# A change to a kernel

A Trainium2 kernel in raw Bass. Each change is traced through the code before it is run; then its result is given, and at the end why.

## The inputs

From the reference program:

~~~python
D_MODEL = 1024
BATCH = 1
SEQ = 512
DEPTH = 2
HEAD_DIM = 64
DSW_GROUPS = ((128, 1), (512, 4), (2048, 16))
DSW_HEADS_PER_GROUP = 4
DSW_HEADS = DSW_HEADS_PER_GROUP * len(DSW_GROUPS)
SB_HEADS = D_MODEL // (4 * HEAD_DIM)
W_A = DSW_HEADS * HEAD_DIM
W_B = SB_HEADS * HEAD_DIM
OUT_A = DSW_HEADS_PER_GROUP * HEAD_DIM
OUT_B = W_B
N_IN = 3 * W_A + 3 * W_B + 2 * D_MODEL
BLOCK = 128
D_FF = 2816
CONV_WIDTH = 3
RMS_EPS = 1e-6
N_MEM = 256
EPS = 1e-6
SC_WIDTH = D_MODEL // 2
SC_GROUPS = 8
CONV_K = 3
POOL_WIDTH = D_MODEL // 2
POOL_WINDOWS = (2, 4, 8, 16)
POOL_GROUP = POOL_WIDTH // len(POOL_WINDOWS)
EVEN_IN = 3 * SC_WIDTH + POOL_WIDTH
EVEN_MIX = SC_WIDTH + POOL_WIDTH
ML_HEADS = 4
ML_HEAD_DIM = 128
ML_WIDTH = ML_HEADS * ML_HEAD_DIM
ML_CHUNK = 64
MLA_HEADS = 8
QK_NOPE = 64
QK_ROPE = 32
V_DIM = 64
Q_LORA = 384
KV_LORA = 256
MLA_WIDTH = MLA_HEADS * V_DIM
Q_BLOCK = 128
ROPE_THETA = 10000.0
ODD_SPLIT = tuple(int(v) for v in np.cumsum(ODD_SIZES)[:-1])
def setup_inputs(seed=0):
    out = dict(first_inputs(seed))
    for name, value in second_inputs(seed + 1).items():
        if name != "x":
            out[name + "_2"] = value
    return out
def setup_inputs(seed=0):
    import zlib
    import numpy as np
    out = dict(_drawn_inputs(seed))
    spreads = {}
    factors = {'b_gate': 8.0,
     'conv_b': 4.266,
     'norm_xattn_g_2': 8.0,
     'mem_norm_g_2': 5.883,
     'od_q_norm_g_2': 8.0,
     'od_kv_norm_g_2': 8.0,
     'od_ml_norm_g_2': 3.228}
    for name, (base, spread) in spreads.items():
        noise = np.random.default_rng([zlib.crc32(name.encode()), seed]).standard_normal(out[name].shape)
        drawn = base * np.exp(spread * noise) if base else spread * noise
        out[name] = __import__('jax').numpy.asarray(drawn.astype(out[name].dtype))
    for name, factor in factors.items():
        out[name] = (out[name] * factor).astype(out[name].dtype)
    return out
~~~

## The kernel

This version passes the check below. Parts that the changes do not touch are left out, as marked.

~~~python
from contextlib import ExitStack
import numpy as np
import concourse.bass as bass
from concourse import mybir
F32 = mybir.dt.float32
F32R = mybir.dt.float32r
I32 = mybir.dt.int32
ALU = mybir.AluOpType
ACT = mybir.ActivationFunctionType
LOG_EXP = "natural_log_exp_and_others"
AX_X = mybir.AxisListType.X
P = 128
S = 512
D = 1024
KT = D // P
# ... lines 16 to 106 left out
def chunk_starts():
    sizes = []
    for l in range(DEPTH):
        sizes += [(f"qk{l}", 8), (f"v{l}", 4), (f"gate{l}", 8), (f"br{l}", 2), (f"wo{l}", 4)]
# ... lines 111 to 126 left out
def block_program(nc, dram, out):
# ... lines 128 to 136 left out
    with ExitStack() as ctx:
# ... lines 138 to 155 left out
        h_hi = sb("h_hi", [P, KT, S], F32R)
        h_lo = sb("h_lo", [P, KT, S], F32R)
        stage = sb("stage", [P, 2, HALF])
        w_hi = sb("w_hi", [P, 2, 2 * HALF], F32R)
        w_lo = sb("w_lo", [P, 2, 2 * HALF], F32R)
        ident = const[:, C_IDENT:C_IDENT + P]
        ones = const[:, C_ONES:C_ONES + P]
        tri = const[:, C_TRI:C_TRI + P]
        later_mask = const[:, C_LATER:C_LATER + P]
        bias = const[:, C_BIAS:].rearrange("p (h n c) -> p h n c", h=SLOTS, n=PLANES)
        with ExitStack() as scope:
            x_tok = sb("x_tok", [P, TT, D], scope=scope)
            rows = sb("rows", [P, len(VEC_ROWS), P], scope=scope)
        with ExitStack() as scope:
            qk_a = sb("qk_a", [P, 12, S], scope=scope)
            qk_b = sb("qk_b", [P, 4, S], scope=scope)
            v_a = sb("v_a", [P, TT, GROUPS * SLOTS // 2, 3, HD], scope=scope)
            v_b = sb("v_b", [P, TT, W_B], scope=scope)
            gate = sb("gate", [P, 2 * KT, S], scope=scope)
            prob = sb("prob", [P, PLANES, S], scope=scope)
            top = sb("top", [P, GROUPS, S], scope=scope)
            top_all = sb("top_all", [P, S], scope=scope)
            row_max = sb("row_max", [P, 16], scope=scope)
        with ExitStack() as scope:
            o_hi = sb("o_hi", [P, 4, S], F32R, scope=scope)
            o_lo = sb("o_lo", [P, 4, S], F32R, scope=scope)
        with ExitStack() as scope:
            hid_hi = sb("hid_hi", [P, 12, S], F32R, scope=scope)
            hid_lo = sb("hid_lo", [P, 12, S], F32R, scope=scope)
            conv = sb("conv", [P, 2, S], scope=scope)
            acted = sb("acted", [P, 2, S], scope=scope)
            hid = sb("hid", [P, 2, S], scope=scope)
            square = sb("square", [P, 2, S], scope=scope)
            normed = sb("normed", [P, 2, S], scope=scope)
            square_sum = sb("square_sum", [P, S], scope=scope)
            side_rstd = sb("side_rstd", [P, S], scope=scope)
        pads = []
        def lay(*items):
            made, at = [], 0
            with ExitStack() as scope:
                for kib, name, shape, dt in items:
                    if kib * 256 > at:
                        pads.append(sb(f"gap{len(pads)}", [P, kib * 256 - at], scope=scope))
                        at = kib * 256
                    made.append(sb(name, [P, *shape], dt, scope=scope))
                    at += int(np.prod(shape))
            return made
        g_c, gated, pooled, y_hi, y, window, pool_w, y_lo = lay(
            (8, "g_c", [4, S], F32), (16, "gated", [4, S], F32),
            (24, "pooled", [4, S], F32), (32, "y_hi", [KT, S], F32R),
            (48, "y", [2, S], F32), (52, "window", [2, S], F32), (56, "pool_w", [4, P], F32),
            (72, "y_lo", [KT, S], F32R))
        hp_hi, hp_lo = lay((72, "hp_hi", [KT, S], F32R), (88, "hp_lo", [KT, S], F32R))
        mem_square, mem_hi, mem_lo, k_x, v_x, q_x, x_prob, x_turned, mem_tok = lay(
            (8, "mem_square", [N_MEM // P, D], F32),
            (16, "mem_hi", [KT, N_MEM], F32R), (24, "mem_lo", [KT, N_MEM], F32R),
            (32, "k_x", [4, N_MEM], F32), (36, "v_x", [N_MEM // P, S], F32), (40, "q_x", [4, S], F32),
            (72, "x_prob", [2, 4 * N_MEM], F32), (80, "x_turned", [2, 2 * S], F32),
            (96, "mem_tok", [N_MEM // P, D], F32))
        xo_hi, xo_lo = lay((0, "xo_hi", [4, S], F32R), (8, "xo_lo", [4, S], F32R))
        (cq_hi, cq_lo, ckv_hi, ckv_lo, k_rope, cos, sin, latent, g_i, g_f, g_sum, g_top, g_one, a_col,
         ml_w, ml_sw, ml_diag, ml_0, ml_1, ml_2, ml_3, ml_floor, q_m, k_m, v_ml, sig_o) = lay(
            (0, "cq_hi", [3, S], F32R), (6, "cq_lo", [3, S], F32R), (12, "ckv_hi", [2, S], F32R),
            (16, "ckv_lo", [2, S], F32R), (20, "k_rope", [S], F32), (22, "cos", [S], F32), (24, "sin", [S], F32),
            (26, "latent", [5, S], F32), (36, "g_i", [S], F32), (38, "g_f", [S], F32), (40, "g_sum", [S], F32),
            (42, "g_top", [S], F32), (44, "g_one", [S], F32), (46, "a_col", [16], F32),
            (47, "ml_w", [1280], F32), (52, "ml_sw", [1280], F32), (57, "ml_diag", [S], F32),
            (60, "ml_0", [S], F32), (62, "ml_1", [S], F32), (64, "ml_2", [S], F32), (66, "ml_3", [S], F32),
            (68, "ml_floor", [2, S], F32),
            (72, "q_m", [4, S], F32), (80, "k_m", [4, S], F32), (88, "v_ml", [TT, S], F32),
            (96, "sig_o", [4, S], F32))
        q_h, v_h, m_prob, m_turned, k_h, rotated = lay(
            (26, "q_h", [MLA_HEADS, S], F32), (42, "v_h", [TT, S], F32), (50, "m_prob", [2, 1280], F32),
            (60, "m_turned", [2, 1280], F32), (72, "k_h", [MLA_HEADS, S], F32), (88, "rotated", [MLA_HEADS, S], F32))
        pos, angle, turns, rest, rest_abs = lay(
            (47, "pos", [S], I32), (49, "angle", [S], F32), (51, "turns", [S], F32), (53, "rest", [S], F32),
            (55, "rest_abs", [S], F32))
        RR = slice(NOPE, QK_DIM)
        branch_in = normed
        square_f, sum_f = lay((72, "square_f", [2, S], F32), (76, "sum_f", [S], F32))
        with ExitStack() as scope:
            x_out = sb("x_out", [P, TT, D], scope=scope)
        o_b = v_a[:, :, :, :, :].rearrange("p t a b c -> p (t a b c)")[:, 0:2 * S].rearrange("p (n c) -> p n c", n=2)
        merged = prob
        o_a = qk_a[:, 2:4, :]
        ST = [0, S, 2 * S - P, 3 * S - 3 * P]
        ST_N = [S - P * kb for kb in range(TT)]
        prob_flat = prob[:, :, :].rearrange("p n c -> p (n c)")
        log_ones = (v_a[:, :, :, :, :].rearrange("p t a b c -> p (t a b c)")[:, 2 * S:2 * S + 1280], prob_flat[:, 0:1280])
        log_sig = top[:, :, :].rearrange("p n c -> p (n c)")[:, 0:1280]
        log_stay = qk_a[:, 8:11, :].rearrange("p n c -> p (n c)")[:, 0:1280]
        landed = [sem("part0_landed"), sem("part1_landed")]
        w_hi_done, w_lo_done = sem("w_hi_done"), sem("w_lo_done")
        w_used = sem("w_used")
        m_free = sem("m_free")
        tokens_landed, inputs_landed, bias_landed = sem("tokens_landed"), sem("inputs_landed"), sem("bias_landed")
        turned, turned_out = sem("turned"), sem("turned_out")
        ones_set, consts_set = sem("ones_set"), sem("consts_set")
        square_done, square_added, spread_done, root_done, rstd_done = (
            sem("square_done"), sem("square_added"), sem("spread_done"), sem("root_done"), sem("rstd_done"))
# ... lines 256 to 269 left out
        br_full, br_free, merged_done, mg_hi_done, mg_lo_done = (
            sem("br_full"), sem("br_free"), sem("merged_done"), sem("mg_hi_done"), sem("mg_lo_done"))
# ... lines 272 to 317 left out
        def result(kind, h):
            if kind == "mla":
                lo = (h % 2) * HD
                return h_hi[lo:lo + HD, 4 + h // 2, :], h_lo[lo:lo + HD, 4 + h // 2, :], slice(lo, lo + HD)
# ... lines 322 to 355 left out
        def _(sp):
# ... lines 357 to 402 left out
            for l in range(DEPTH):
# ... lines 404 to 422 left out
                c0 = start[f"wo{l}"][0]
# ... lines 424 to 498 left out
        def _(pe):
# ... lines 500 to 512 left out
            def operand(hi, lo, n=S):
                def at(k):
                    return hi[:, k, 0:n], lo[:, k, 0:n]
                return at
            hidden = operand(hid_hi, hid_lo)
            normal = operand(h_hi, h_lo)
# ... lines 519 to 521 left out
            def two_tiles(c, s, rhs, k, widths=(P, P), n=S):
                chunk_in(c)
                for m in range(2):
                    last = product(M[2 * s + m][0:widths[m], 0:n], weight(s, m, widths[m]), rhs, k)
                last.then_inc(w_used, 1)
# ... lines 527 to 550 left out
            def first_tiles(c, s, rhs, split, n=S, order=range(KT)):
                chunk_in(c)
                for j, k in enumerate(order):
                    pe.wait_ge(split[0], split[1] + j + 1)
                    b_hi, b_lo = rhs(k)
                    for m in range(2):
                        bank = M[2 * s + m][:, 0:n]
                        a_hi, a_lo = weight(s, m)(k)
                        pe.matmul(bank, a_hi, b_hi, start=(j == 0), stop=False)
                        pe.matmul(bank, a_hi, b_lo, start=False, stop=False)
                        last = pe.matmul(bank, a_lo, b_hi, start=False, stop=(j == KT - 1))
                last.then_inc(w_used, 1)
            def normed_tiles(name, n_norm):
                c0, n = start[name]
                first_tiles(c0, 0, normal, tiles_of(n_norm))
                norm(n_norm)
                two_tiles(c0 + 1, 1, normal, KT)
                with pe.Fori(1, n // 2) as i:
                    for s in range(2):
                        two_tiles(i * 2 + (c0 + s), s, normal, KT)
            def feed_forward(l, n_norm):
                for half, (f0, n) in enumerate(HALVES):
# ... lines 573 to 575 left out
                    else:
                        with pe.Fori(0, n // 2) as i:
                            for s in range(2):
                                two_tiles(i * 2 + (c0 + s), s, normal, KT)
# ... lines 580 to 674 left out
            def gate_tile(l, j, m, k0=0, k1=KT):
# ... lines 676 to 678 left out
                last = product(M[2 * (c % 2) + m][:, :], weight(c % 2, m), normal, KT, k0, k1)
# ... lines 680 to 688 left out
                last.then_inc(turned, 1)
            pe.wait_ge(inputs_landed, 16 * INPUTS)
            pe.wait_ge(turned_out, KT - 2)
            for g, (at, n) in enumerate(VEC_ROWS):
                last = pe.transpose(A[1][:, at:at + n], rows[0:n, g, :], ident[0:n, 0:n])
            last.then_inc(turned, 1)
            for l in range(DEPTH):
                if l == 0:
                    pe.wait_ge(turned_out, KT + 1)
                normed_tiles(f"qk{l}", 2 * l)
                c0 = start[f"v{l}"][0]
                token_major(c0, 0, h_hi, h_lo, KT, TT)
                pe.wait_ge(perm_done, (l + 1) * 2 * KT)
                for g in (1, 2):
                    token_major(c0 + g, g % 2, hp_hi, hp_lo, KT, TT)
                token_major(c0 + 3, 1, h_hi, h_lo, KT, TT)
                for h in range(SLOTS):
                    mixture_head(l, h)
                for h in range(SLOTS):
                    stick_head(l, h)
                c0 = start[f"br{l}"][0]
                def branch_product(j, ab):
                    n, m = divmod(j, 4)
                    def branch(k):
                        o = ab * HALF + k * S + m * P
                        return w_hi[:, n, o:o + P], w_lo[:, n, o:o + P]
                    def mixed(k):
                        return o_hi[:, 2 * ab + k, :], o_lo[:, 2 * ab + k, :]
                    return product(M[2 * (j % 2) + ab][:, :], branch, mixed, 2)
                chunk_in(c0)
                pe.wait_ge(o_lo_done, 2 * l + 1)
                for j in range(2):
                    pe.wait_ge(br_free, l * KT + j + 1)
                    if j == 1:
                        pe.wait_ge(m_free, c0 + 2)
                    branch_product(j, 0)
                pe.wait_ge(o_lo_done, 2 * l + 2)
                for j in range(KT):
                    n, m = divmod(j, 4)
                    if j == 4:
                        pe.wait_ge(w_lo_done, 2 * (c0 + n) + 2)
                    if j >= 2:
                        pe.wait_ge(br_free, l * KT + j + 1)
                        branch_product(j, 0)
# ... lines 733 to 743 stand in the diff
                n0 = AT0[kind]
                def score(h):
                    for i in range(TT - 1, 0, -1):
                        scores(h, i, head_banks(h)[i])
                    if h >= 2:
                        pe.wait_ge(at_out, n0 + h - 1)
                    scores(h, 0, head_banks(h)[0]).then_inc(at_scores, 1)
                score(0)
                for h in range(heads):
                    if h + 1 < heads:
                        score(h + 1)
                    bank = head_banks(h)
                    pe.wait_ge(at_norm, n0 + h + 1)
                    for kt in range(key_tiles):
                        for i in range(first_q[kt] // P, TT):
                            last = pe.transpose(bank[kt][:, i * P:(i + 1) * P],
                                                prob_[:, h % 2, at[i] + kt * P:at[i] + (kt + 1) * P], ident)
                    last.then_inc(at_turned, 1)
                    pe.wait_ge(at_back, n0 + h + 1)
                    rows_ = result(kind, h)[2]
                    for kt in range(key_tiles):
                        last = pe.matmul(bank[0][rows_, first_q[kt]:], values(h, kt),
                                         turned_[:, h % 2, turned_at[kt]:turned_at[kt] + S - first_q[kt]],
                                         start=(kt == 0), stop=(kt == key_tiles - 1))
                    last.then_inc(at_pv, 1)
            def memory_beside(l, n):
                if n == 0:
                    pe.wait_ge(mem_landed, 16 * (N_MEM // P) * (l + 1))
                    for k in range(KT):
                        for t in range(N_MEM // P):
                            last = pe.transpose(memory_tile(k)[:, t * P:(t + 1) * P], mem_tok[:, t, k * P:(k + 1) * P],
                                                ident)
                        if k % 2 == 1:
                            last.then_inc(mem_turned, 1)
                if n == 1:
                    pe.wait_ge(mem_lo_done, KT * (l + 1))
                    pe.wait_ge(mem_col, l + 1)
                    for t in range(N_MEM // P):
                        last = pe.transpose(A[0][:, t * P:(t + 1) * P], side_col[:, t:t + 1].broadcast_to([P, P]), ident)
                    last.then_inc(mem_spread, 1)
            def cross_attention(l):
                c0 = start[f"xkv{l}"][0]
                n0 = AT0[f"x{l}"]
                memory = operand(mem_hi, mem_lo, N_MEM)
                for n in range(2):
                    two_tiles(c0 + n, n, memory, KT, n=N_MEM)
# ... lines 790 to 795 left out
                two_tiles(c0, 0, normal, KT)
# ... lines 797 to 816 left out
                attended = operand(xo_hi, xo_lo)
# ... lines 818 to 824 left out
                product(M[2][:, :], weight(1, 0), normal, KT)
# ... lines 826 to 828 left out
                product(M[3][:, :], weight(1, 1), normal, KT).then_inc(w_used, 1)
# ... lines 830 to 855 left out
            for n in range(8):
                if n == 0:
                    first_tiles(c0, 0, normal, tiles_of(MIX[0]))
# ... lines 859 to 861 left out
                else:
                    two_tiles(c0 + n, n % 2, normal, KT)
# ... lines 864 to 871 left out
            mixed = operand(y_hi, y_lo)
            first_tiles(c0, 0, mixed, (ev_y_lo, 0), order=Y_ORDER)
            memory_beside(0, 0)
            for n in range(1, 4):
                two_tiles(c0 + n, n % 2, mixed, KT)
# ... lines 877 to 879 left out
            first_tiles(c0, 0, normal, tiles_of(MIX[1]))
            norm(MIX[1])
            for n in range(1, 4):
                two_tiles(c0 + n, n % 2, normal, KT)
            for n in range(2):
                token_major(c0 + 4 + n, n, h_hi, h_lo, KT, TT)
            for n in range(2):
                two_tiles(c0 + 6 + n, n, normal, KT)
            c0 = start["od_lat"][0]
            for n in range(4):
                two_tiles(c0 + n, n % 2, normal, KT, widths=(P, QK_DIM) if n == 2 else (P, P))
# ... lines 891 to 933 left out
            for n in range(4):
                two_tiles(start["od_uq"][0] + n, n % 2, operand(cq_hi, cq_lo), 3, widths=(QK_DIM, QK_DIM))
            for n in range(4):
                two_tiles(start["od_ukv"][0] + n, n % 2, operand(ckv_hi, ckv_lo), 2)
# ... lines 938 to 957 left out
            for n in range(4):
                two_tiles(start["od_out"][0] + n, n % 2, normal, KT)
# ... lines 960 to 970 left out
        def _(pool):
            for l in range(DEPTH):
                pool.wait_ge(w_used, start[f"qk{l}"][0] + 3)
                for k in range(KT):
                    pool.wait_ge(h_lo_done, split_norm(2 * l) + k + 1)
                    pool.tensor_copy(as_residue(hp_hi[:, k, :], 1), by_residue(h_hi[:, k, :], 1)).then_inc(perm_done, 1)
                    pool.tensor_copy(as_residue(hp_lo[:, k, :], 1), by_residue(h_lo[:, k, :], 1)).then_inc(perm_done, 1)
        @block.scalar
        def _(act):
            def split_hi(c, s, n=HALF):
                act.wait_ge(w_used, c + 1)
                for part in range(2):
                    act.wait_ge(landed[part], c * 16 + 16)
                    act.activation(w_hi[:, s, part * HALF:part * HALF + n], stage[:, part, 0:n], ACT.Copy)\
# ... lines 985 to 997 left out
            def gained_hi(n, k, src=x, hi=h_hi, tokens=S):
                act.activation(hi[:, k, 0:tokens], src[:, k, 0:tokens], ACT.Copy, scale=gain_at(n, k)).then_inc(h_hi_done, 1)
# ... lines 1000 to 1004 left out
            def splits_and_squares(name, n_norm, n_split=None, held=False, beside=None):
                c0, n = start[name]
                per_chunk = KT // n
                n_split = n_norm if n_split is None else n_split
                def chunk(c, s, k):
                    split_hi(c + 2, s)
                    act.wait_ge(m_free, c + 3)
                    for m in range(per_chunk):
                        squared(n_norm, k + m, (s * per_chunk + m) % 2)
                        if n_norm == FINAL:
                            final_squared(k + m, (s * per_chunk + m) % 2)
                        if not held:
                            gained_hi(n_split, k + m)
                chunk(c0, 0, 0)
                if beside is not None:
                    memory_hi(beside)
                chunk(c0 + 1, 1, per_chunk)
                if beside is not None:
                    act.wait_ge(mem_spread, beside + 1)
                    act.activation(side_rstd[:, 0:N_MEM], A[0][:, 0:N_MEM], ACT.Copy).then_inc(mem_row, 1)
                if n > 4:
                    with act.Fori(1, n // 2 - 1) as i:
                        for s in range(2):
                            chunk(i * 2 + (c0 + s), s, i * (2 * per_chunk) + s * per_chunk)
                chunk(c0 + n - 2, 0, KT - 2 * per_chunk)
                chunk(c0 + n - 1, 1, KT - per_chunk)
                for k in range(KT if held else 0):
                    gained_hi(n_split, k)
            def memory_hi(l):
                for k in range(KT):
                    act.wait_ge(mem_turned, KT // 2 * l + k // 2 + 1)
                    act.activation(mem_hi[:, k, :], memory_tile(k), ACT.Copy, scale=col("mem_norm_g_2", l * KT + k))\
# ... lines 1037 to 1065 left out
            def norm(n, hi):
                before = normed_tiles_before(n)
                norm_rows(n, side_rstd)
                for k in range(NORMS[n][0]):
                    act.wait_ge(normed_done, before + k + 1)
                    act.activation(hi[:, k, :], normed[:, k % 2, :], ACT.Copy).then_inc(h_hi_done, 1)
            def feed_forward(l, kind, next_norm):
                for half, (f0, n) in enumerate(HALVES):
                    c0 = start[f"up{l}{half}"][0]
                    u0 = up_counts(l, half)
                    with act.Fori(0, n // 2) as i:
                        for s in range(2):
# ... lines 1078 to 1091 left out
                            act.activation(hid_hi[:, i * 2 + s, :], hid[:, s, :], ACT.Copy).then_inc(hid_hi_done, 1)
                    if half == 0:
                        splits(f"down{l}{half}")
                    elif sum(start[f"down{l}{half}"]) < chunks:
                        act.preload_act_table_set(LOG_EXP)
                        splits_and_squares(f"down{l}{half}", next_norm, MIX[0] if next_norm == FINAL else None)
# ... lines 1098 to 1118 left out
            def mixture_head(l, h):
# ... lines 1120 to 1125 left out
                for g in range(GROUPS):
                    act.activation(nat(top[:, g, :], g), over(A[g][:, :], g), ACT.Copy).then_inc(max_copied, 1)
                if h:
                    gate_split(l, h - 1)
                for plane in range(PLANES):
                    act.wait_ge(turned_plane, PLANES * n + plane + 1)
                    skip = P if plane == 1 else 0
                    act.activation(prob[:, plane, skip:], A[plane][:, skip:], ACT.Copy).then_inc(plane_back, 1)
# ... lines 1134 to 1140 left out
                act.wait_ge(den_step, n + 1)
                act.activation(top[lo:lo + HD, 1, :], top[lo:lo + HD, 1, :], ACT.Exp, scale=-1.0)\
                   .then_inc(den_done, 1)
            def stick_head(l, h):
                n = l * SLOTS + h
                log_one = log_ones[h % 2]
                act.wait_ge(z_done, n + 1)
                if h >= 2:
                    act.wait_ge(st_pv, n - 1)
                for bank, at, width in ((A[0], 0, S), (A[1], S, S - P), (A[2], 2 * S - P, S - P)):
                    act.activation(log_one[:, at:at + width], bank[:, 0:width], ACT.Abs, scale=HD ** -0.5)\
                       .then_inc(st_act, 1)
                act.wait_ge(st_act, 4 * n + 3)
                act.activation(log_one, log_one, ACT.Exp, scale=-1.0).then_inc(st_act, 1)
                act.wait_ge(st_act, 4 * n + 4)
                act.activation(log_one, log_one, ACT.Ln, bias=1.0).then_inc(log_done, 1)
                gate_split(l, SLOTS + h - 1)
                gate_sigmoid(l, SLOTS + h - 1)
                act.wait_ge(st_arg, n + 1)
                act.activation(log_one, log_sig, ACT.Exp).then_inc(st_exp, 1)
            split_hi(0, 0)
            split_hi(1, 1)
            act.preload_act_table_set(LOG_EXP)
            for k in range(KT):
                act.wait_ge(turned_out, k + 1)
                squared(0, k, k % 2)
            act.wait_ge(consts_set, 3)
            for k in range(KT):
                gained_hi(0, k)
            for l in range(DEPTH):
                norm_rows(2 * l)
                norm_columns(2 * l, rstd_col, 2 * TT)
                for stage_name in (f"qk{l}", f"v{l}"):
                    splits(stage_name)
                for h in range(SLOTS):
                    mixture_head(l, h)
                for h in range(SLOTS):
                    stick_head(l, h)
                    if h == 0:
                        act.wait_ge(o_done, (l + 1) * SLOTS)
                        act.activation(o_hi[:, 0:2, :], o_a[:, :, :], ACT.Copy).then_inc(o_hi_done, 1)
                act.wait_ge(a_free, (l + 1) * SLOTS)
                act.activation(o_hi[:, 2:4, :], o_b[:, :, :], ACT.Copy).then_inc(o_hi_done, 1)
                gate_split(l, 2 * SLOTS - 1)
                gate_sigmoid(l, 2 * SLOTS - 1)
# ... lines 1186 to 1195 stand in the diff
            def attend(kind):
                heads, key_tiles, widths, at, turned_at, first_q, prob_, turned_, scale = attention(kind)
                n0 = AT0[kind]
                def exps(h):
                    act.wait_ge(at_max, n0 + h + 1)
                    for i in range(TT):
                        last = act.activation(prob_[:, h % 2, at[i]:at[i] + widths[i]],
                                              head_banks(h)[i][:, 0:widths[i]], ACT.Exp,
                                              bias=neg_max[:, 4 * (h % 2) + i:4 * (h % 2) + i + 1], scale=scale,
                                              accum_out=soft_den[:, 4 * (h % 2) + i:4 * (h % 2) + i + 1])
                    last.then_inc(at_exp, 1)
                exps(0)
                for h in range(heads):
                    act.wait_ge(at_turned, n0 + h + 1)
                    for kt in range(key_tiles):
                        last = act.activation(turned_[:, h % 2, turned_at[kt]:turned_at[kt] + S - first_q[kt]],
                                              head_banks(h)[kt][:, first_q[kt]:], ACT.Copy)
                    last.then_inc(at_back, 1)
                    if h + 1 < heads:
                        exps(h + 1)
                    act.wait_ge(at_pv, n0 + h + 1)
                    hi, _, rows_ = result(kind, h)
                    act.activation(hi, head_banks(h)[0][rows_, :], ACT.Copy).then_inc(at_hi, 1)
            def straight_splits(name):
                c0, n = start[name]
                for c in range(c0, c0 + n):
                    split_after(c, c % 2)
            def cross_attention(l):
                n0 = AT0[f"x{l}"]
                c0 = start[f"xkv{l}"][0]
                split_after(c0, 0)
                split_after(c0 + 1, 1)
                norm_rows(XATTN[l])
                split_after(c0 + 2, 0)
                split_after(c0 + 3, 1)
                c0 = start[f"xq{l}"][0]
                split_after(c0, 0)
                def exps(h):
                    act.wait_ge(at_max, n0 + h + 1)
                    for i in range(TT):
                        j = 4 * (h % 2) + i
                        last = act.activation(x_prob[:, h % 2, i * N_MEM:(i + 1) * N_MEM], cross_scores(h, i), ACT.Exp,
                                              bias=neg_max[:, j:j + 1], scale=P ** -0.5, accum_out=soft_den[:, j:j + 1])
                    last.then_inc(at_exp, 1)
                def back(h):
                    act.wait_ge(at_turned, n0 + h + 1)
                    for kt in range(N_MEM // P):
                        last = act.activation(x_turned[:, h % 2, kt * S:(kt + 1) * S], cross_banks[h][kt][:, :], ACT.Copy)
                    last.then_inc(at_back, 1)
                def attended_hi(h):
                    act.wait_ge(at_pv, n0 + h + 1)
                    act.activation(xo_hi[:, h, :], cross_banks[h][0][:, :], ACT.Copy).then_inc(at_hi, 1)
# ... lines 1248 to 1260 left out
                splits_and_squares(f"xo{l}", FFN[l])
                norm_rows(FFN[l])
                feed_forward(2 + l, "silu", MIX[1] if l == 0 else LAST_NORM)
            def round_y(t):
                act.wait_ge(ev_y, t + 1)
                act.activation(y_hi[:, Y_ORDER[t], :], y[:, t % 2, :], ACT.Copy).then_inc(ev_y_hi, 1)
# ... lines 1267 to 1275 left out
            splits_and_squares("ev_out", XATTN[0], beside=0)
# ... lines 1277 to 1331 left out
            for h in range(ML_HEADS):
# ... lines 1333 to 1347 left out
                act.activation(h_hi[:, h, :], ml_2[:, :], ACT.Copy).then_inc(ml_hi, 1)
# ... lines 1349 to 1351 left out
            act.activation(k_h[RR, :, :], k_rope[RR, :].unsqueeze(1).broadcast_to([ROPE, MLA_HEADS, S]), ACT.Copy)\
# ... lines 1353 to 1355 left out
            splits_and_squares("od_out", XATTN[1], held=True, beside=1)
# ... lines 1357 to 1359 left out
        def _(dve):
            def split_lo(c, s, n=HALF):
                for part in range(2):
                    dve.wait_ge(w_hi_done, c * 2 + (part + 1))
                    dve.tensor_tensor(w_lo[:, s, part * HALF:part * HALF + n], stage[:, part, 0:n],
                                      w_hi[:, s, part * HALF:part * HALF + n].bitcast(F32), ALU.subtract)\
# ... lines 1366 to 1385 left out
            def norm(n, src, hi, lo, gain):
# ... lines 1387 to 1395 left out
                for k in range(kt):
# ... lines 1397 to 1399 left out
                    dve.tensor_tensor(lo[:, k, :], normed[:, k % 2, :], hi[:, k, :].bitcast(F32), ALU.subtract)\
                       .then_inc(h_lo_done, 1)
            def gained_lo(n, k, src=x, hi=h_hi, lo=h_lo, tokens=S):
                dve.wait_ge(h_hi_done, k + (split_norm(n) + 1))
                dve.scalar_tensor_tensor(lo[:, k, 0:tokens], src[:, k, 0:tokens], gain_at(n, k),
                                         hi[:, k, 0:tokens].bitcast(F32), ALU.mult, ALU.subtract).then_inc(h_lo_done, 1)
# ... lines 1406 to 1409 left out
            def memory_lo(l):
                for k in range(KT):
                    dve.wait_ge(mem_hi_done, KT * l + k // 2 * 2 + 2)
                    dve.scalar_tensor_tensor(mem_lo[:, k, :], memory_tile(k), col("mem_norm_g_2", l * KT + k),
                                             mem_hi[:, k, :].bitcast(F32), ALU.mult, ALU.subtract).then_inc(mem_lo_done, 1)
            def add_residual(name, n_norm, n_split=None, held=False, beside=None, banks=None):
                c0, n = start[name]
                per_chunk = KT // n
                n_split = n_norm if n_split is None else n_split
                clear_sum(n_norm)
                if n_norm == FINAL:
                    dve.memset(sum_f[:, :], 0.0).then_inc(final_added, 1)
                def chunk(c, s, k, pair=None):
                    dve.wait_ge(w_used, c + 3)
                    for m in range(per_chunk):
                        bank = pair[m] if pair else M[2 * s + m]
                        added = dve.tensor_tensor(x[:, k + m, :], x[:, k + m, :], bank[:, :], ALU.add)
                    added.then_inc(m_free, 1)
                    split_lo(c + 2, s)
                    for m in range(per_chunk):
                        add_square(n_norm, k + m, (s * per_chunk + m) % 2)
                        if n_norm == FINAL:
                            add_final_square(k + m, (s * per_chunk + m) % 2)
                        if not held:
                            gained_lo(n_split, k + m)
                if banks or beside is not None:
                    for j in range(n):
                        chunk(c0 + j, j % 2, j * per_chunk, banks[j] if banks else None)
                        if j == 0 and beside is not None:
                            memory_lo(beside)
                else:
                    with dve.Fori(0, n // 2) as i:
                        for s in range(2):
                            chunk(i * 2 + (c0 + s), s, i * (2 * per_chunk) + s * per_chunk)
                for k in range(KT if held else 0):
                    gained_lo(n_split, k)
            def feed_forward(l, kind, n_norm, next_norm):
                dve.wait_ge(rstd_done, n_norm + 1)
                for half, (f0, n) in enumerate(HALVES):
                    c0 = start[f"up{l}{half}"][0]
                    u0 = up_counts(l, half)
                    with dve.Fori(0, n // 2) as i:
                        for s in range(2):
# ... lines 1453 to 1473 left out
                            dve.tensor_tensor(hid_lo[:, i * 2 + s, :], hid[:, s, :],
                                              hid_hi[:, i * 2 + s, :].bitcast(F32), ALU.subtract)\
# ... lines 1476 to 1483 left out
                    if half == 1 and c0 + count < chunks:
                        add_residual(f"down{l}{half}", next_norm, MIX[0] if next_norm == FINAL else None)
# ... lines 1486 to 1509 left out
            def mixture_head(l, h):
# ... lines 1511 to 1531 left out
                dve.tensor_tensor(blocks, blocks, row_max[:, :].unsqueeze(2).broadcast_to([P, 16, P]), ALU.subtract)\
# ... lines 1533 to 1541 left out
                dve.tensor_tensor(top[:, :, :], top[:, :, :], top_all[:, :].unsqueeze(1).broadcast_to([P, GROUPS, S]),
                                  ALU.subtract).then_inc(top_shift, 1)
# ... lines 1544 to 1563 left out
            def stick_head(l, h):
# ... lines 1565 to 1576 left out
                dve.tensor_tensor(log_sig, log_sig, log_one, ALU.subtract).then_inc(st_dve, 1)
# ... lines 1578 to 1600 left out
                if h == 0:
                    dve.wait_ge(o_hi_done, 2 * l + 1)
                    dve.tensor_tensor(o_lo[:, 0:2, :], o_a[:, :, :], o_hi[:, 0:2, :].bitcast(F32), ALU.subtract)\
# ... lines 1604 to 1626 left out
            for l in range(DEPTH):
                dve.memset(v_a[:, :, :, 1, :], 1.0).then_inc(ones_set, 1)
                dve.wait_ge(rstd_done, 2 * l + 1)
                c0 = start[f"qk{l}"][0]
                for j in range(8):
                    c = c0 + j
                    dve.wait_ge(w_used, c + 3)
                    for m in range(2):
                        if j < 6:
                            g = j % 3
                            dst = as_residue(qk_a[:, 2 * j + m, :], g)
                        else:
                            g = 0
                            dst = qk_b[:, 2 * (j - 6) + m, :]
                        last = dve.tensor_tensor(dst, by_residue(M[2 * (c % 2) + m][:, :], g), by_residue(rstd[:, :], g),
                                                 ALU.mult)
                    last.then_inc(m_free, 1)
                    split_after(c, c % 2)
                c0 = start[f"v{l}"][0]
                dve.wait_ge(col_done, columns_before(2 * l) + 1)
                for j in range(4):
                    c = c0 + j
                    dve.wait_ge(w_used, c + 3)
                    for b in range(2):
                        src = M[2 * (c % 2) + b][:, :]
                        for t in range(2):
                            token = 2 * b + t
                            values = src[:, t * 2 * P:(t + 1) * 2 * P]
                            if j == GROUPS:
                                last = dve.tensor_scalar(v_b[:, token, :], values, rstd_col[:, token:token + 1], None, ALU.mult)
                                continue
                            at = token + (TT if j else 0)
                            last = dve.tensor_scalar(
                                v_a[:, token, 2 * j:2 * j + 2, 0:3:2, :],
                                values.rearrange("p (a e c) -> p a e c", a=2, e=2), rstd_col[:, at:at + 1], None, ALU.mult)
                    last.then_inc(m_free, 1)
                    split_after(c, c % 2)
                for h in range(SLOTS):
                    mixture_head(l, h)
                mixture_out(l, SLOTS - 1)
                for h in range(SLOTS):
                    stick_head(l, h)
                gate_read(l, 2 * SLOTS - 1)
                stick_out(l, SLOTS - 1)
                dve.wait_ge(o_hi_done, 2 * l + 2)
                dve.tensor_tensor(o_lo[:, 2:4, :], o_b[:, :, :], o_hi[:, 2:4, :].bitcast(F32), ALU.subtract)\
                   .then_inc(o_lo_done, 1)
# ... lines 1674 to 1680 stand in the diff
                    n, m = divmod(j, 4)
                    dve.wait_ge(gate_done, l * 8 + SLOTS + j // 2 + 1)
                    jj = l * KT + j
                    if m < 3:
                        dve.wait_ge(br_full, l * 6 + n * 3 + m + 1)
                    else:
                        dve.wait_ge(w_used, c0 + n + 3)
                    if j >= 2:
                        dve.wait_ge(mg_lo_done, jj - 1)
                    dve.tensor_tensor(merged[:, j % 2, :], gate[:, j, :], M[2 * (j % 2)][:, :], ALU.mult)
                    dve.tensor_tensor(merged[:, 2 + j % 2, :], gate[:, KT + j, :], M[2 * (j % 2) + 1][:, :], ALU.mult)\
                       .then_inc(br_free, 1)
                    dve.wait_ge(br_free, jj + 3)
                    dve.tensor_tensor(merged[:, j % 2, :], merged[:, j % 2, :], merged[:, 2 + j % 2, :], ALU.add)\
                       .then_inc(merged_done, 1)
                    if j:
                        merged_rest(j - 1)
                    if j == KT - 1:
                        merged_rest(j)
# ... lines 1700 to 1706 stand in the diff
            dve.scalar_tensor_tensor(square_f[:, 1, :], A[1][:, :], 1.0 / D, square_f[:, 0, :], ALU.mult, ALU.mult)\
               .then_inc(final_mean, 1)
            dve.wait_ge(final_mix, 1)
            dve.wait_ge(rstd_done, FINAL + 1)
            dve.tensor_tensor(rstd[:, :], square_f[:, 1, :], side_rstd[:, :], ALU.mult).then_inc(rstd_done, 1)
            dve.wait_ge(rstd_done, MIX[0] + 1)
            done = [0]
            def link(instruction):
                done[0] += 1
                instruction.then_inc(chain, 1)
                dve.wait_ge(chain, done[0])
            def read_out(name, c, tiles, by_row=True):
                dve.wait_ge(w_used, c + 3)
                for dst, src, factor in tiles:
                    if factor is None:
                        last = dve.tensor_copy(dst, src)
                    elif by_row:
                        last = dve.tensor_tensor(dst, src, factor, ALU.mult)
                    else:
                        last = dve.tensor_scalar(dst, src, factor, None, ALU.mult)
                last.then_inc(m_free, 1)
                split_after(c, c % 2)
            def attend(kind, beside=None):
                heads, key_tiles, widths, at, turned_at, first_q, prob_, turned_, scale = attention(kind)
                n0 = AT0[kind]
                def maxima(h):
                    col0 = 4 * (h % 2)
                    dve.wait_ge(at_scores, n0 + h + 1)
                    for i in range(TT):
                        last = dve.tensor_reduce(soft_max[:, col0 + i:col0 + i + 1], head_banks(h)[i][:, 0:widths[i]],
                                                 AX_X, ALU.max)
                    last.then_inc(at_reduced, 1)
                    dve.wait_ge(at_reduced, n0 + h + 1)
                    dve.tensor_scalar(neg_max[:, col0:col0 + 4], soft_max[:, col0:col0 + 4], -scale, None, ALU.mult)\
                       .then_inc(at_max, 1)
                maxima(0)
                for h in range(heads):
                    col0 = 4 * (h % 2)
                    dve.wait_ge(at_exp, n0 + h + 1)
                    dve.reciprocal(soft_den[:, col0:col0 + 4], soft_den[:, col0:col0 + 4]).then_inc(at_recip, 1)
                    dve.wait_ge(at_recip, n0 + h + 1)
                    for i in range(TT):
                        part = prob_[:, h % 2, at[i]:at[i] + widths[i]]
                        last = dve.tensor_scalar(part, part, soft_den[:, col0 + i:col0 + i + 1], None, ALU.mult)
                    last.then_inc(at_norm, 1)
# ... lines 1752 to 1757 left out
                    dve.tensor_tensor(lo, head_banks(h)[0][rows_, :], hi.bitcast(F32), ALU.subtract).then_inc(at_out, 1)
            def cross_attention(l):
# ... lines 1760 to 1790 left out
                def attended_lo(h):
                    dve.wait_ge(at_hi, n0 + h + 1)
                    dve.tensor_tensor(xo_lo[:, h, :], cross_banks[h][0][:, :], xo_hi[:, h, :].bitcast(F32), ALU.subtract)\
# ... lines 1794 to 1811 left out
                add_residual(f"xo{l}", FFN[l], banks=xo_banks)
# ... lines 1813 to 1819 left out
            def y_split():
# ... lines 1821 to 1823 left out
                dve.tensor_tensor(y_lo[:, tile, :], y[:, t % 2, :], y_hi[:, tile, :].bitcast(F32), ALU.subtract)\
# ... lines 1825 to 1836 left out
            def pool(g):
# ... lines 1838 to 1846 left out
                dve.scalar_tensor_tensor(pooled[:, g, width:], src[:, width:], 1.0 / width, pooled[:, g, width:],
                                         ALU.mult, ALU.subtract)
                link(dve.tensor_tensor(pooled[:, g, 0:width], head, pooled[:, g, 0:width], ALU.subtract))
# ... lines 1850 to 1881 left out
            add_residual("ev_out", XATTN[0], beside=0)
# ... lines 1883 to 1930 left out
            link(dve.tensor_tensor(g_f[H4, :], g_f[H4, :], g_one[H4, :], ALU.subtract))
            link(dve.memset(g_one[H4, :], 1.0))
            link(dve.tensor_tensor_scan(g_sum[H4, :], g_one[H4, :], g_f[H4, :], 0.0, ALU.mult, ALU.add))
            link(dve.tensor_tensor(g_i[H4, :], g_i[H4, :], g_sum[H4, :], ALU.subtract))
# ... lines 1935 to 1952 left out
            for h in range(ML_HEADS):
# ... lines 1954 to 1966 left out
                dve.tensor_tensor(h_lo[:, h, :], ml_2[:, :], h_hi[:, h, :].bitcast(F32), ALU.subtract).then_inc(ml_out, 1)
# ... lines 1968 to 1996 left out
            add_residual("od_out", XATTN[1], held=True, beside=1)
# ... lines 1998 to 2027 left out
~~~

## The check

Each version is built for the chip and then run in the instruction-level simulator with its race detector on. The run must end, and the outputs must be finite and agree with the reference within bounds. A version can fail by a data race, a semaphore race, a deadlock, NaN or inf, wrong values, a read of memory that it has not written, or a refusal by the build. The simulator fills memory that was never written with NaN and refuses most reads of bytes that still belong to an earlier tile.

## Change 1, to the kernel above

~~~diff
--- before.py
+++ after.py
@@ -733,11 +733,12 @@
                     branch_product(j, 1).then_inc(w_used if m == 3 else br_full, 1)
                 c0 = start[f"wo{l}"][0]
                 pe.wait_ge(br_free, l * KT + KT + 1)
-                first_tiles(c0, 0, normal, (mg_lo_done, KT * l))
-                two_tiles(c0 + 1, 1, normal, KT)
+                merged_tiles = operand(hp_hi, hp_lo)
+                first_tiles(c0, 0, merged_tiles, (mg_lo_done, KT * l))
+                two_tiles(c0 + 1, 1, merged_tiles, KT)
                 with pe.Fori(1, 2) as i:
                     for s in range(2):
-                        two_tiles(i * 2 + (c0 + s), s, normal, KT)
+                        two_tiles(i * 2 + (c0 + s), s, merged_tiles, KT)
                 feed_forward(l, 2 * l + 1)
             def attend(kind, scores, values):
                 heads, key_tiles, widths, at, turned_at, first_q, prob_, turned_, _ = attention(kind)
@@ -1186,10 +1187,10 @@
                 c0 = start[f"br{l}"][0]
                 for j in range(KT):
                     act.wait_ge(merged_done, l * KT + j + 1)
-                    act.activation(h_hi[:, j, :], merged[:, j % 2, :], ACT.Copy).then_inc(mg_hi_done, 1)
+                    act.activation(hp_hi[:, j, :], merged[:, j % 2, :], ACT.Copy).then_inc(mg_hi_done, 1)
                     if j % 4 == 3:
                         split_after(c0 + j // 4, (c0 + j // 4) % 2)
-                splits_and_squares(f"wo{l}", 2 * l + 1, held=True)
+                splits_and_squares(f"wo{l}", 2 * l + 1)
                 norm_rows(2 * l + 1)
                 feed_forward(l, "conv", 2 * l + 2)
             final_norms()
@@ -1674,7 +1675,7 @@
                 gate_split(l, 2 * SLOTS - 1)
                 def merged_rest(j):
                     dve.wait_ge(mg_hi_done, l * KT + j + 1)
-                    dve.tensor_tensor(h_lo[:, j, :], merged[:, j % 2, :], h_hi[:, j, :].bitcast(F32), ALU.subtract)\
+                    dve.tensor_tensor(hp_lo[:, j, :], merged[:, j % 2, :], hp_hi[:, j, :].bitcast(F32), ALU.subtract)\
                        .then_inc(mg_lo_done, 1)
                 c0 = start[f"br{l}"][0]
                 for j in range(KT):
@@ -1700,7 +1701,7 @@
                     if m == 3:
                         pass_banks(c0 + n)
                         split_after(c0 + n, (c0 + n) % 2)
-                add_residual(f"wo{l}", 2 * l + 1, held=True)
+                add_residual(f"wo{l}", 2 * l + 1)
                 feed_forward(l, "conv", 2 * l + 1, 2 * l + 2)
             dve.wait_ge(final_root, 1)
             dve.wait_ge(spread_done, MIX[0] + 1)
~~~

### Trace

1. The diff, hunk by hunk.
   - PE, `wo{l}`: defines `merged_tiles = operand(hp_hi, hp_lo)` and passes it to `first_tiles` and three `two_tiles` calls in place of `normal`. It touches hp_hi, hp_lo, banks M, `mg_lo_done` and `w_used`.
   - Activation engine: the high half of `merged` now goes to `hp_hi[:, j, :]`, still incrementing `mg_hi_done`. `splits_and_squares(f"wo{l}", ...)` loses `held=True`, so `gained_hi` writes h_hi inside each chunk.
   - Vector engine, `merged_rest`: writes `hp_lo[:, j, :]`, reads `hp_hi[:, j, :]`, increments `mg_lo_done`.
   - Vector engine: `add_residual(f"wo{l}", ...)` loses `held=True`, so `gained_lo` runs inside each chunk.

2. The operands. hp_hi and hp_lo are `[KT, S]` F32R, the shape and dtype of h_hi and h_lo, so `operand` slices `[:, k, 0:512]` are legal for matmul. `hp_hi[:, j, :].bitcast(F32)` matches the old form. Names resolve: both come from `lay((72, "hp_hi", ...), (88, "hp_lo", ...))`, before the block. Nothing is refused here.

3. Does dropping `held` overwrite something still being read? Formerly the wo products read h_hi and h_lo, so the gained tiles had to be kept back until the last chunk. Now the wo products read hp_hi and hp_lo, and `gained_hi(n_split, k + m)` writes h_hi. The last earlier h readers in PE order are `gate_tile` products, which precede the branch products. The first wo chunk needs `w_used` at c+3 and comes after `act.wait_ge(merged_done, ...)` for all eight tiles, which follow `gate_done`. Counts of `h_hi_done` per norm stay at eight, and both engines drop the flag together, so `gained_lo`'s wait `k + split_norm(n) + 1` matches. This closes.

4. Where do hp_hi and hp_lo lie? `lay` opens an `ExitStack`, allocates from the same base as the other scopes, and places items at stated KiB. So hp_hi is 72 to 88 KiB and hp_lo 88 to 104 KiB past that base. The attention scope, from its shapes in bytes per partition:
   - qk_a: 12 x 512 x 4 = 24 KiB, 0 to 24.
   - qk_b: 4 x 2 = 8 KiB, 24 to 32.
   - v_a: TT = 4, `GROUPS * SLOTS // 2` = 6, so 4 x 6 x 3 x 64 x 4 = 18 KiB, 32 to 50.
   - v_b: 4 x 256 x 4 = 4 KiB, 50 to 54.
   - gate: 16 x 2 = 32 KiB, 54 to 86.
   - prob: starts at 86, 2 KiB per plane, at least four planes since `merged[:, 2 + j % 2, :]` indexes 3.
   
   gate tile i is therefore at 54 + 2i. Tile 9 is 72 to 74, tile 15 is 84 to 86. `merged = prob`, so merged plane 0 is 86 to 88, plane 1 is 88 to 90, plane 2 is 90 to 92, plane 3 is 92 to 94.

5. Hence hp_hi[:, j] occupies gate tile 9 + j for j = 0 to 6, and hp_hi[:, 7] is merged plane 0. hp_lo[:, 0] is merged plane 1, hp_lo[:, 1] plane 2, hp_lo[:, 2] plane 3. The old use fits this layout: Pool fills hp before the value projections, and the PE reads it for `g in (1, 2)` before the heads fill gate and prob. In the new use the merge loop is still reading gate and merged. Is each gate tile dead before its bytes are rewritten?

6. Trips by hand, l = 0.
   - j = 0: the Vector engine reads `gate[:, 0, :]` and `gate[:, KT + 0, :]` = tile 8, adds, and raises `merged_done` to 1.
   - The Activation engine: `act.wait_ge(merged_done, l * KT + j + 1)` passes at 1, then writes hp_hi[:, 0], that is gate tile 9, 72 to 74 KiB.
   - j = 1: the Vector engine waits on `gate_done` and `br_full`, then reads `gate[:, KT + 1, :]` = gate tile 9. `if j >= 2: dve.wait_ge(mg_lo_done, jj - 1)` does not apply.
   
   The Activation write needs only `merged_done` 1. The Vector read of tile 9 comes after that increment and signals `br_free` and later `merged_done` 2, which the write does not await. In the other direction `gate_done` and `br_full` are not raised by this write. The two accesses are unordered on 2 KiB in every partition.

7. Could program order or another wait close it? They are on two engines, and the Trainium skill's architecture page says engines run in parallel and synchronise only through semaphores. The later trips do gain an order, of the wrong kind. At j = 2, the wait is `mg_lo_done` >= 1, which follows `mg_hi_done` 1 only. hp_hi[:, 1] covers gate tile 10, written after `merged_done` 2, while j = 2 reads tile 10, again unordered. At j = 7, tile 15 is read against hp_hi[:, 6], with the same shape of gap. So trips 1 to 7 all read a gate tile that `hp_hi` covers, most of them unordered against its write.

8. The low half. In trip j = 1, after the add into merged plane 1, `merged_rest(0)` writes hp_lo[:, 0], which is merged plane 1 at 88 to 90. The Activation engine reads `merged[:, 1, :]` after `merged_done` 2, with nothing ordering it against that write. This is a second unordered pair, and it also destroys the tile's contents before `merged_rest(1)` reads plane 1. In trip j = 2, `merged_rest(1)` rewrites plane 2 at 90 to 92, read earlier on the same engine, so that one is less urgent.

9. Remaining places. The FFN scope puts square at 60 to 64, normed 64 to 68, square_sum 68 to 70 and side_rstd 70 to 72, all below 72, so the wo phase itself leaves hp alone; the clash lies only in the merge loop. For the next layer, Pool rewrites hp after `pool.wait_ge(w_used, start["qk1"][0] + 3)`, past all wo products. No wait was added or removed, only moved into the chunks, where each `gained_lo` waits for the `gained_hi` of its own chunk, so likely no new cycle appears. All of hp_hi and hp_lo are written before `first_tiles` reads them, through `mg_lo_done`.

10. Weighing. Values would also come out wrong, since merged plane 1 is overwritten and gate tiles may be replaced. But the unordered Activation write of hp_hi[:, 0] against the Vector read of gate tile 9 is present on every schedule and is met in the second merge trip, before any output exists. The expectation is that the race detector stops on it.

Verdict before the run: it fails with a data race (chance of passing: 3 in 100).

### Result

The version failed with a data race.

~~~text
RaceCondition: Single-core race (core 0)
WRITE(hp_hi) without proper synchronization with prior op READ(gate) which is DVE instruction #282, but this WRITE is only synchronized with DVE instructions through #280.
Prior Instruction I-14209 : DVE TensorTensor out=[dt.float32@prob_set+1536:[[2048, 128], [1, 512]]] in=[dt.float32@gate_set+4608:[[8192, 128], [1, 512]], dt.float32@M3_set:[[512, 128], [1, 512]]] op=AluOpType.mult  update:S[br_free]++1
Current Instruction I-11318 : ACT Activation wait:S[merged_done]>=1 out=[dt.float32r@hp_hi_set:[[4096, 128], [1, 512]]] in=[dt.float32@prob_set:[[2048, 128], [1, 512]], 0, 1, 0] func=ActivationFunctionType.Copy  update:S[mg_hi_done]++1
~~~

## Trying a fix

Steps 5 and 6 found it: hp_hi starts on gate tile 9, 72 KiB into the scopes. In the message gate_set+4608 is that tile (9 times 512), read by DVE instruction #282, while the ACT write of hp_hi tile 0 awaits only merged_done 1, which covers #280. A home outside gate and merged is needed.

~~~diff
--- before.py
+++ after.py
@@ -207,4 +207,5 @@
             (72, "y_lo", [KT, S], F32R))
         hp_hi, hp_lo = lay((72, "hp_hi", [KT, S], F32R), (88, "hp_lo", [KT, S], F32R))
+        merged_hi, merged_lo = lay((16, "merged_hi", [KT, S], F32R), (32, "merged_lo", [KT, S], F32R))
         mem_square, mem_hi, mem_lo, k_x, v_x, q_x, x_prob, x_turned, mem_tok = lay(
             (8, "mem_square", [N_MEM // P, D], F32),
@@ -734,5 +735,5 @@
                 c0 = start[f"wo{l}"][0]
                 pe.wait_ge(br_free, l * KT + KT + 1)
-                merged_tiles = operand(hp_hi, hp_lo)
+                merged_tiles = operand(merged_hi, merged_lo)
                 first_tiles(c0, 0, merged_tiles, (mg_lo_done, KT * l))
                 two_tiles(c0 + 1, 1, merged_tiles, KT)
@@ -1188,5 +1189,5 @@
                 for j in range(KT):
                     act.wait_ge(merged_done, l * KT + j + 1)
-                    act.activation(hp_hi[:, j, :], merged[:, j % 2, :], ACT.Copy).then_inc(mg_hi_done, 1)
+                    act.activation(merged_hi[:, j, :], merged[:, j % 2, :], ACT.Copy).then_inc(mg_hi_done, 1)
                     if j % 4 == 3:
                         split_after(c0 + j // 4, (c0 + j // 4) % 2)
@@ -1676,5 +1677,5 @@
                 def merged_rest(j):
                     dve.wait_ge(mg_hi_done, l * KT + j + 1)
-                    dve.tensor_tensor(hp_lo[:, j, :], merged[:, j % 2, :], hp_hi[:, j, :].bitcast(F32), ALU.subtract)\
+                    dve.tensor_tensor(merged_lo[:, j, :], merged[:, j % 2, :], merged_hi[:, j, :].bitcast(F32), ALU.subtract)\
                        .then_inc(mg_lo_done, 1)
                 c0 = start[f"br{l}"][0]
~~~

The new pair fills 16 to 48 KiB, clear of o_hi and o_lo below, gate and merged above, and square from 60. Its earlier tenants, qk_a from tile 8, qk_b and most of v_a, serve the heads, which precede the first merged_done. Later hid_hi and hid_lo overwrite it only after up products that follow wo. The remaining risk is a left-out late reader there, or of h_hi once held is gone; both look unlikely. Chance of passing: 86 in 100.

The patched version passed the check.

The pass confirms that the pair at 16 to 48 KiB ends the conflict within the check; the patched version was not run on a chip. It is a cure, because both merged halves leave `gate` and `prob` and no wait is added. Dropping `held` is kept, but the change's reuse of `hp_hi` and `hp_lo` is given up. The four hunks passed together, so none is proven alone. That nothing else still uses those bytes rests partly on left-out lines.

## Why change 1 failed

The deciding rule, from the message, is that a write to shared bytes must be ordered after the earlier read of them; the addresses follow from the code. Before the change the same loop wrote `h_hi` and `h_lo`, which share no bytes with `gate` or `prob`.

A chip would be harmed: the Trainium skill's architecture page orders engines only through semaphores, so the gate tile could be replaced before it is multiplied.

The trace in hindsight. The forecast before the first run was right, and steps 4 to 6 decided it. The result settles the overlap, which rested on packed allocation by the left-out `sb`.

Step 8 is false in "so that one is less urgent": `hp_lo[:, 1]` is prob plane 2, and trip j = 4 writes `merged[:, 2 + j % 2, :]`, plane 2 again, so that low half is lost before the PE reads it (not run). Step 5 placed `hp_hi[:, 7]` on plane 0 but did not follow it: `merged_rest(6)` reads plane 0 unordered with that write (not run).

Step 8's second fault, `hp_lo[:, 0]` on plane 1, was not shown by a run of its own; the patched version lacks it, since `merged_lo` ends at 48 KiB.

To carry over. When a change reuses a scratch buffer that shares addresses with other scopes, work out which tiles it covers and whether each may still be read or written for its old use once its new writer's wait is met.
